# A change to a kernel

A Trainium2 kernel in raw Bass. Each change is traced through the code before it is run; then its result is given, and at the end why.

## The inputs

From the reference program:

~~~python
D_MODEL = 1024
BATCH = 1
SEQ = 1024
DEPTH = 1
CHUNK = 64
HEAD_DIM = 64
A_HEADS = 8
A_KV_HEADS = 2
A_GROUP = A_HEADS // A_KV_HEADS
A_WINDOW = 128
A_WIN_CHUNKS = A_WINDOW // CHUNK
REL_BUCKETS = 32
REL_MAX_DIST = 128
B_HEADS = 4
B_KEY_DIM = 64
B_VAL_DIM = 64
C_HEADS = 4
C_HEAD_DIM = 64
C_GROUPS = 2
C_STATE = 64
C_CONV = 4
D_HEADS = 4
D_QBLOCK = 128
N_BRANCH = 4
A_Q_W = A_HEADS * HEAD_DIM
A_KV_W = A_KV_HEADS * HEAD_DIM
B_K_W = B_HEADS * B_KEY_DIM
B_V_W = B_HEADS * B_VAL_DIM
C_INNER = C_HEADS * C_HEAD_DIM
C_BC_W = C_GROUPS * C_STATE
C_CONV_DIM = C_INNER + 2 * C_BC_W
D_W = D_HEADS * HEAD_DIM
IN_SPLITS = (A_Q_W, A_KV_W, A_KV_W, B_K_W, B_K_W, B_V_W, B_V_W, C_INNER, C_CONV_DIM, C_HEADS, D_W, D_W, D_W, D_HEADS, N_BRANCH * D_MODEL)
D_IN = sum(IN_SPLITS)
N_EXPERTS = 64
N_EXPERT_GROUPS = 8
TOPK_GROUPS = 4
TOP_K = 6
EXPERT_FF = 256
SHARED_FF = 256
ROUTED_SCALE = 2.5
MOE_BLOCK = 128
MOE_BLOCKS_PER_STEP = 8
DEEPNORM_ALPHA = (2.0 * DEPTH) ** 0.25
~~~

The reference program's inputs, by name, type and shape:

~~~text
x: float32 [1, 1024, 1024]
ln_in_g: float32 [1024]
ln_in_b: float32 [1024]
w_in: float32 [1, 1024, 7432]
a_sinks: float32 [1, 8]
rel_bias: float32 [32, 8]
b_lower_bounds: float32 [1, 256]
b_norm_w: float32 [1, 256]
c_conv_w: float32 [1, 4, 512]
c_conv_b: float32 [1, 512]
c_dt_bias: float32 [1, 4]
c_a_log: float32 [1, 4]
c_d_skip: float32 [1, 4]
c_norm_w: float32 [1, 256]
d_f_bias: float32 [1, 4]
w_br_a: float32 [1, 512, 1024]
w_br_b: float32 [1, 256, 1024]
w_br_c: float32 [1, 256, 1024]
w_br_d: float32 [1, 256, 1024]
w_out: float32 [1, 1024, 1024]
ln1_g: float32 [1, 1024]
ln1_b: float32 [1, 1024]
w_router: float32 [1, 1024, 64]
router_bias: float32 [1, 64]
w_exp_gate: float32 [1, 64, 1024, 256]
w_exp_up: float32 [1, 64, 1024, 256]
w_exp_down: float32 [1, 64, 256, 1024]
w_sh_gate: float32 [1, 1024, 256]
w_sh_up: float32 [1, 1024, 256]
w_sh_down: float32 [1, 256, 1024]
ln2_g: float32 [1, 1024]
ln2_b: float32 [1, 1024]
~~~

## The kernel

This version passes the check below. Parts that the changes do not touch are left out, as marked.

~~~python
from contextlib import ExitStack
import numpy as np
import concourse.bass as bass
from concourse import mybir
F32 = mybir.dt.float32
BF16 = mybir.dt.bfloat16
U32 = mybir.dt.uint32
I32 = mybir.dt.int32
ALU = mybir.AluOpType
ACT = mybir.ActivationFunctionType
AX = mybir.AxisListType
P = 128
D = 1024
T = 1024
KT = D // P
NT = T // P
HALF = 512
HD = 64
A_HEADS, A_PAIRS = 8, 4
WIN = 192
SUB = 16
NSUB = P // SUB
NE, TOPK, GROUPS, TOPG = 64, 6, 8, 4
FF = 256
OVER = 47
AHEAD = 1
NB = NE + AHEAD
ALPHA = 2.0 ** 0.25
# ... lines 29 to 35 stand in the diff
CDT, DQ, DK, DV, DF, GATE = 2560, 2564, 2820, 3076, 3332, 3336
HT0 = 0
YT0 = HT0 + KT * T
W0 = YT0 + 10 * T
SLOT = KT * 256
R1 = W0 + 2 * SLOT
R2 = R1 + 8192
R3 = R2 + 8192
WK = R3 + 6400
ARENA = WK + 5400
class Shared:
    pass
class Slot:
    def __init__(self, pieces, units):
        self.pieces, self.units = pieces, units
def bcast(ap, shape):
    return ap.to_broadcast(shape)
def setup(nc, ctx, ins):
    g = Shared()
    g.nc, g.ctx, g.ins = nc, ctx, ins
    def sb(name, shape, dt=F32):
        return ctx.enter_context(nc.sbuf_tensor(name, shape, dt))
    stage_sems = []
    def keep(name):
        return nc.alloc_semaphore(name=name)
    def sem(name):
        stage_sems.append(keep(name))
        return stage_sems[-1]
    def release():
        nc.clear_and_free_semaphores(stage_sems)
        stage_sems.clear()
        nc.all_engine_barrier()
    g.sb, g.sem, g.keep, g.release = sb, sem, keep, release
    g.arena = sb("arena", [P, ARENA])
    def region(at, *dims):
        n = int(np.prod(dims))
        assert at + n <= ARENA
        names = "abcd"[:len(dims)]
        ap = g.arena[:, at:at + n]
        if len(dims) == 1:
            return ap
        kw = {c: d for c, d in zip(names, dims)}
        return ap.rearrange(f"p ({' '.join(names)}) -> p {' '.join(names)}", **kw)
    g.region = region
    g.bank = ctx.enter_context(nc.psum_tensor("banks", [P, 8, HALF], F32))
    g.hT = region(HT0, KT, T)
    g.yT = region(YT0, 10, T)
    g.wslot = [region(W0 + i * SLOT, KT, 256) for i in range(2)]
    g.qA = region(R1, A_PAIRS, T)
    g.kA = region(R1 + 4096, 2, HD + T)
    g.vA = region(R1 + 4096 + 2 * (HD + T), NT, P)
    g.qB = region(R2, 2, T)
    g.fB = region(R2 + 2048, 2, T)
    g.igB = region(R2 + 4096, NT, 512)
    g.cX = region(R3, 4, T + 3)
    g.zC = region(R3 + 4 * (T + 3), NT, 256)
    g.qD = region(R1, 2, T)
    g.kD = region(R1 + 2048, 2, T)
    g.vD = region(R1 + 2048 + 4096, NT, 256)
    g.ident = sb("ident", [P, P])
    g.ident16 = sb("ident16", [P, P], BF16)
    g.neg_below = sb("neg_below", [P, P], BF16)
    g.neg_above = sb("neg_above", [P, P], BF16)
    g.g_in, g.b_in = sb("g_in", [P, KT]), sb("b_in", [P, KT])
    g.rows = sb("rows", [8, T])
    g.tok_rows = sb("tok_rows", [P, NT, 8])
    g.sinks = sb("sinks", [P, A_HEADS])
    g.dskip = sb("dskip", [P, 4])
    g.rowbias, g.rowlog = sb("rowbias", [8, 1]), sb("rowlog", [8, 1])
    g.lbB = sb("lbB", [P, 2])
    g.normB, g.normC = sb("normB", [P, 2]), sb("normC", [P, 2])
    g.convw, g.convb = sb("convw", [P, 4, 4]), sb("convb", [P, 4])
    g.relb, g.onehot = sb("relb", [32, A_HEADS]), region(YT0 + 9 * T, 256)[0:32]
    g.index, g.list, g.flag = sb("index", [P, 4, 4], U32), sb("list", [P, 4, 2]), sb("flag", [P, 1])
    g.row_to, g.pad_row = sb("row_to", [P, 4], U32), sb("pad_row", [P, 1])
    g.row, g.weight = sb("row", [P, 4, 1]), sb("weight", [P, 4])
    g.relwide = region(WK + 3584, A_HEADS, P)[0:32]
    g.const_ready, g.params = keep("const_ready"), keep("params")
    g.proj_ready, g.proj_read = keep("proj_ready"), keep("proj_read")
    g.w_loaded = [keep("w_loaded0"), keep("w_loaded1")]
    return g
def plan_slots(g):
# ... lines 118 to 127 left out
    def plain(dst):
        return lambda act, h, bank: [(dst[:, h * HALF:(h + 1) * HALF], bank)]
    def halves(dst, off):
        return lambda act, h, bank: [
            (dst[0:HD, 0, off + h * HALF:off + (h + 1) * HALF], bank[0:HD]),
            (dst[HD:P, 1, off + h * HALF:off + (h + 1) * HALF], bank[HD:P])]
# ... lines 134 to 157 left out
    g.slots_b = len(S)
# ... lines 159 to 162 left out
    gate_slots(g, 0, GATES_B)
    g.slots_c = len(S)
    gate_slots(g, GATES_B, GATES_B + GATES_C)
    g.slots_d = len(S)
    gate_slots(g, GATES_B + GATES_C, SPILLED, whole_units=False)
# ... lines 168 to 170 left out
    g.first_unit = [sum(len(s.units) for s in S[:n]) for n in range(len(S) + 1)]
    g.gate_unit = [u for u, (n, unit) in enumerate(g.U) if unit[4] is None]
    g.gate_number = {u: v for v, u in enumerate(g.gate_unit)}
    g.gates = g.nc.dram_tensor("gates", [4 * SPILLED, P, HALF], F32, kind="Internal").ap()
    g.spilled = g.keep("spilled")
# ... lines 176 to 182 left out
def load_slot(g, sp, n):
    if n >= 2:
        sp.wait_ge(g.proj_ready, g.first_unit[n - 1])
    for at, src in g.S[n].pieces:
        sp.dma_start(g.wslot[n % 2][:, :, at:at + src.shape[2]], src).then_inc(g.w_loaded[n % 2], 16)
# ... lines 188 to 194 left out
def project_part(g, pe, u, q, banks):
    n, (kind, col, width, at, _) = g.U[u]
    if u == g.first_unit[n] and q == 0:
# ... lines 198 to 201 left out
    if kind == "fm":
        mm = pe.matmul(bank[0:width], w[:, q, col:col + width], g.hT[:, q, at * HALF:(at + 1) * HALF],
# ... lines 204 to 213 left out
def read_unit(g, act, u, banks):
    n, (kind, col, width, at, place) = g.U[u]
    act.wait_ge(g.proj_ready, u + 1)
    bank = proj_bank(g, u, banks)
    for dst, src in place(act, at, bank if kind == "tm" else bank[0:width]):
        ins = act.activation(dst, src, ACT.Copy)
    ins.then_inc(g.proj_read, 1)
def filler(g, pe, first_slot, last_slot):
    parts = [(u, q) for u in range(g.first_unit[first_slot], g.first_unit[last_slot]) for q in range(KT)]
    def fill(n=None):
        n = len(parts) if n is None else n
        for u, q in parts[:n]:
            project_part(g, pe, u, q, (6, 7))
        del parts[:n]
    return fill
def stage_gate(g, act, u, staging):
    v = g.gate_number[u]
    act.wait_ge(g.proj_ready, u + 1)
    if v:
        act.wait_ge(g.spilled, 16 * v)
    act.activation(staging, proj_bank(g, u, (6, 7)), ACT.Copy).then_inc(g.proj_read, 1)
def stager(g, act, first_slot, last_slot, staging):
    units = list(range(g.first_unit[first_slot], g.first_unit[last_slot]))
    done = [0]
    def stage(n=None):
        n = len(units) if n is None else min(n, len(units))
        for u in units[done[0]:n]:
            if u in g.gate_number:
                stage_gate(g, act, u, staging)
            else:
                read_unit(g, act, u, (6, 7))
        done[0] = max(done[0], n)
    return stage
def spill_gates(g, sp, first_slot, last_slot, staging):
    for n in range(first_slot, last_slot):
        for u in range(g.first_unit[n], g.first_unit[n + 1]):
            if u in g.gate_number:
                sp.wait_ge(g.proj_read, u + 1)
                v = g.gate_number[u]
                sp.dma_start(g.gates[v], staging).then_inc(g.spilled, 16)
        load_slot(g, sp, n + 2)
    sp.wait_ge(g.spilled, 16 * (v + 1))
def norm_in_and_project(g):
# ... lines 257 to 275 left out
    n_units = g.first_unit[g.slots_a]
# ... lines 277 to 288 left out
    tok = [[g.hT[:, k, h * HALF:(h + 1) * HALF] for h in range(2)] for k in half]
    t1, t2 = g.region(R2 + 4096, 4, HALF), g.region(R2 + 6144, 4, HALF)
    t3, t4 = g.region(R3 + 2056, 4, HALF), g.region(R3 + 4 * (T + 3), 4, HALF)
    t3_late = g.region(YT0, 4, HALF)
# ... lines 293 to 304 left out
    def kept(n, r):
        a, b = g.block_out[n]
        place = {0: (a, 0), 1: (a, 0), 2: (a, 1), 5: (a, 1), 4: (b, 1), 3: (b, 0), 6: (b, 0)}[r]
        return place[0][:, place[1] * HALF:(place[1] + 1) * HALF]
# ... lines 309 to 318 left out
    with nc.Block() as block:
        @block.sync
        def _(sp):
            for m in range(4):
                sp.dma_start(x[:, m, :], xt[m]).then_inc(x_in[m], 16)
            load_slot(g, sp, 0)
            load_slot(g, sp, 1)
# ... lines 326 to 341 left out
            load_slot(g, sp, 2)
# ... lines 343 to 351 left out
            for n in range(3, g.slots_a + 2):
                if 0 <= n - 2 - g.blocks_from < N:
                    sp.wait_ge(prod, 7 * (n - 1 - g.blocks_from))
                load_slot(g, sp, n)
            sp.wait_ge(bias_in, 48)
        @block.gpsimd
        def _(pool):
# ... lines 359 to 363 left out
            pool.affine_select(out=g.ident[:], in_=g.ident[:], compare_op=ALU.not_equal, fill=1.0, base=0,
                               pattern=[[-1, P]], channel_multiplier=1).then_inc(g.const_ready, 1)
            pool.affine_select(out=g.ident16[:], in_=g.ident16[:], compare_op=ALU.not_equal, fill=1.0, base=0,
                               pattern=[[-1, P]], channel_multiplier=1).then_inc(g.const_ready, 1)
            pool.affine_select(out=g.neg_below[:], in_=g.neg_below[:], compare_op=ALU.is_ge, fill=NEG, base=0,
                               pattern=[[1, P]], channel_multiplier=-1).then_inc(g.const_ready, 1)
            pool.affine_select(out=g.neg_above[:], in_=g.neg_above[:], compare_op=ALU.is_ge, fill=NEG, base=0,
# ... lines 371 to 439 left out
        def _(act):
# ... lines 441 to 446 left out
            def turned(h):
                for k in range(0, KT, 2):
                    i = h * KT + k
                    act.wait_ge(xT_ready, i + 1)
                    act.activation(g.hT[:, k, h * HALF:(h + 1) * HALF], turn_bank(h, k), ACT.Identity,
# ... lines 452 to 457 left out
            for u in range(3):
                read_unit(g, act, u, banks)
            turned(1)
            read_unit(g, act, 3, banks)
# ... lines 462 to 468 left out
            for u in range(4, g.rows_unit):
                read_unit(g, act, u, banks)
# ... lines 471 to 484 left out
            for u in range(g.rows_unit, n_units):
                read_unit(g, act, u, banks)
        @block.vector
        def _(dve):
            def statistics(i):
                now = tile_group(i)
                for m in range(now.start, now.stop):
                    dve.wait_ge(x_in[m], 16)
                    for a in range(2):
                        dve.bn_stats(stats[:, m, a, :], x[:, m, a * HALF:(a + 1) * HALF]).then_inc(stat_done, 1)
# ... lines 495 to 507 left out
            def turned(h):
                for k in range(1, KT, 2):
                    i = h * KT + k
                    dve.wait_ge(xT_ready, i + 1)
                    dve.tensor_scalar(g.hT[:, k, h * HALF:(h + 1) * HALF], turn_bank(h, k),
# ... lines 513 to 693 left out
def mix_a(g):
# ... lines 695 to 712 left out
    def sync(sp):
        for n in range(g.slots_a, g.slots_b):
            load_slot(g, sp, n + 2)
    def tensor(pe):
# ... lines 717 to 749 left out
        fill = filler(g, pe, g.slots_a, g.slots_b)
        pe.wait_ge(masked, 4)
        for i in range(N + 5):
            if i < N:
                score(i)
            fill(1)
            if 2 <= i < N + 2:
                turn(i - 2)
            fill(1)
# ... lines 759 to 762 left out
        fill()
# ... lines 764 to 774 left out
                    in1=g.biasA[:, 4 * h + j, lo(m):], scale=0.125, scalar=g.sinks[:, 4 * h + j:4 * h + j + 1],
                    op0=ALU.add, op1=ALU.max, accum_out=maxA[:, m, h, j:j + 1]).then_inc(rowmax, 1)
            dve.wait_ge(rowmax, 2 * (u + 1))
            dve.tensor_scalar(negA[:, m, :, j], maxA[:, m, :, j], -1.0, None, ALU.mult).then_inc(negmax, 1)
        def turned(u):
            dve.wait_ge(pT_ready, u + 1)
            if u >= 2:
                dve.wait_ge(pv_done, u - 1)
            dve.tensor_copy(probsT[u % 2].rearrange("p a b n -> p (a b n)"),
                            bank[:, 2 + u % 2, :]).then_inc(pT_read, 1)
        def norm(m):
            dve.wait_ge(sink_exp, m + 1)
            dve.tensor_tensor(sumA[:, m], sumA[:, m], sinkA[:, m], ALU.add).then_inc(den_done, 1)
            dve.wait_ge(den_done, m + 1)
            dve.reciprocal(sumA[:, m], sumA[:, m]).then_inc(rden, 1)
            dve.wait_ge(rden, m + 1)
            dve.wait_ge(pv_done, 4 * (m + 1))
            if m:
                dve.wait_ge(yT_ready, m)
            dve.tensor_tensor(y.rearrange("p (h n) -> p h n", h=A_HEADS),
                              bank[:, 4 + m % 2, :].rearrange("p (h n) -> p h n", h=A_HEADS),
                              bcast(sumA[:, m].rearrange("p a b -> p (a b)").unsqueeze(2), [P, A_HEADS, HD]),
                              ALU.mult).then_inc(y_done, 1)
        for i in range(N + 4):
            if i < N:
                row_max(i)
                if i % 4 == 3:
                    m = i // 4
                    dve.wait_ge(negmax, i + 1)
                    dve.tensor_tensor(sinkA[:, m].rearrange("p a b -> p (a b)"), g.sinks[:],
                                      negA[:, m].rearrange("p a b -> p (a b)"), ALU.add).then_inc(sink_gap, 1)
            if 2 <= i < N + 2:
                turned(i - 2)
            if i >= 7 and (i - 7) % 4 == 0:
                norm((i - 7) // 4)
    def scalar(act):
        stage = stager(g, act, g.slots_a, g.slots_b, None)
        for u in range(N + 1):
            if u < N:
                m, j = divmod(u, 4)
                act.wait_ge(negmax, u + 1)
                for h in range(2):
                    p = probs[u % 2][:, h, HD + lo(m):]
                    act.activation(p, p, ACT.Exp, bias=negA[:, m, h, j:j + 1],
                                   accum_out=sumA[:, m, h, j:j + 1]).then_inc(probs_done, 1)
                if j == 3:
                    act.wait_ge(sink_gap, m + 1)
                    act.activation(sinkA[:, m], sinkA[:, m], ACT.Exp).then_inc(sink_exp, 1)
            stage(2 * u // KT)
            if u >= 9 and (u - 9) % 4 == 0:
                m = (u - 9) // 4
                read_yT(act, m)
        for m in range(NT - 2, NT):
            read_yT(act, m)
        stage()
    return mixer(sync, None, tensor, vector, scalar)
def mix_b(g):
    nc, sem, bank = g.nc, g.sem, g.bank
    N = 2 * NT
    key = g.region(YT0 + 6144, 2, T)
    gapsb = [g.region(YT0 + 8192 + 1024 * i, NSUB, P) for i in range(2)]
    o_all = g.region(WK, NT, 256)
    at = WK + 2048
    qz = [g.region(at + 1024 + 256 * i, 2, P) for i in range(2)]
    att = [g.region(at + 1536 + 256 * i, 2, P) for i in range(2)]
    expb = g.region(at + 2048, P)
    qdec = g.region(at + 2176, P)
    kdec = g.region(at + 2304, P)
    kdecT = g.region(at + 2432, P)
    state = g.region(at + 2560, 2, 2, HD)
    qgap = g.region(at + 2816, NSUB, SUB)
    sq = g.region(YT0 + 8192, NT, 256)
    ss = g.sb("ssB", [P, NT, 4])
    (cleared, gap, gap_min, gap_exp, kf, qg, qg_min,
     qg_exp, qz_done, expb_done, qdec_done, klast, kdec_done, att_ready, att_read, att_cut, kT_ready, kT_read, o_ready,
     o_read, u_ready, st_done, gt, tail, sse, ssq, n1, yT_ready, yT_read) = [
        sem("b_" + n) for n in (
            "cleared gap gap_min gap_exp kf qg qg_min "
            "qg_exp qz expb qdec klast kdec att_ready att_read att_cut kT_ready kT_read o_ready "
            "o_read u_ready state gt tail sse ssq n1 yT_ready yT_read").split()]
# ... lines 855 to 862 stand in the diff
    def mids(j, m):
        return g.fB[:, j, m * P + SUB // 2 - 1:(m + 1) * P:SUB]
    def cut(pool, u):
        pool.wait_ge(att_read, u + 1)
# ... lines 867 to 873 stand in the diff
            b = tile(g.fB[:, j, :], m)
            if u >= 2:
                pool.wait_ge(att_ready, u - 1)
            pool.tensor_tensor(gapsb[u % 2], bcast(mids(j, m).unsqueeze(2), [P, NSUB, P]),
                               bcast(b.unsqueeze(1), [P, NSUB, P]), ALU.subtract).then_inc(gap, 1)
        for u in range(2):
            subtract(u)
        pool.wait_ge(g.a_yT_read, NT)
        for i in range(2):
            pool.memset(qz[i], 0.0).then_inc(cleared, 1)
        pool.memset(state, 0.0).then_inc(cleared, 1)
        pool.wait_ge(cleared, 3)
        for u in range(N):
            if u >= 2:
                subtract(u)
            if u >= 1:
                cut(pool, u - 1)
        cut(pool, N - 1)
# ... lines 892 to 901 stand in the diff
            act.activation(gapsb[u % 2], gapsb[u % 2], ACT.Exp).then_inc(gap_exp, 1)
            act.wait_ge(qg_min, u + 1)
            act.activation(qgap, qgap, ACT.Exp).then_inc(qg_exp, 1)
        exps(0)
        read_beside()
        for u in range(N):
            m, j = divmod(u, 2)
            b, k = tile(g.fB[:, j, :], m), u % 2
            if u:
                act.wait_ge(st_done, 2 * u)
            act.activation(expb, b, ACT.Exp).then_inc(expb_done, 1)
            if u:
                act.wait_ge(kT_ready, u)
            act.activation(kdec, b, ACT.Exp, bias=b[:, P - 1:P], scale=-1.0).then_inc(klast, 1)
            act.wait_ge(att_ready, u + 1)
            if u >= 2:
                act.wait_ge(o_ready, u - 1)
            act.activation(att[k], bank[:, k, 0:256].rearrange("p (h n) -> p h n", h=2),
                           ACT.Copy).then_inc(att_read, 1)
            act.wait_ge(kT_ready, u + 1)
            if u:
                act.wait_ge(u_ready, u)
            act.activation(kdecT, bank[:, 2, 0:P], ACT.Copy).then_inc(kT_read, 1)
            if u + 1 < N:
                exps(u + 1)
            read_beside()
            if j:
                act.wait_ge(o_ready, u + 1)
                act.activation(o_all[:, m, :], bank[:, 3 + m % 2, 0:256], ACT.Copy).then_inc(o_read, 1)
        act.wait_ge(kdec_done, N)
        act.wait_ge(g.proj_read, g.first_unit[g.slots_b])
        act.activation(gt_buf, g_in, ACT.Tanh, scale=0.5).then_inc(gt, 1)
        read_beside()
        act.wait_ge(sse, 1)
        act.activation(ss[:], ss[:], ACT.Sqrt).then_inc(ssq, 1)
        read_beside()
        for m in range(NT):
            act.wait_ge(yT_ready, m + 1)
            for j in range(2):
                ins = act.activation(tile(g.yT[:, 4 + j, :], m), bank[:, m % 2, j * P:(j + 1) * P], ACT.Copy,
                                     scale=g.normB[:, j:j + 1])
            ins.then_inc(yT_read, 1)
        read_beside(len(beside))
    def vector(dve):
        dve.wait_ge(cleared, 3)
        def factors(u):
            m, j = divmod(u, 2)
            k = u % 2
            b, q, kk = tile(g.fB[:, j, :], m), tile(g.qB[:, j, :], m), tile(key[:, j, :], m)
            if u:
                dve.wait_ge(qz_done, 2 * u)
            dve.tensor_tensor(qgap, b.rearrange("p (i s) -> p i s", i=NSUB),
                              bcast(mids(j, m).unsqueeze(2), [P, NSUB, SUB]), ALU.subtract).then_inc(qg, 1)
            dve.wait_ge(gap, u + 1)
            dve.tensor_scalar(gapsb[k], gapsb[k], CLAMP, None, ALU.min).then_inc(gap_min, 1)
            dve.wait_ge(qg, u + 1)
            dve.tensor_scalar(qgap, qgap, CLAMP, None, ALU.min).then_inc(qg_min, 1)
            dve.wait_ge(gap_exp, u + 1)
            dve.tensor_tensor(gapsb[k], gapsb[k], bcast(kk.unsqueeze(1), [P, NSUB, P]), ALU.mult).then_inc(kf, 1)
            dve.wait_ge(qg_exp, u + 1)
            if u >= 2:
                dve.wait_ge(att_ready, u - 1)
            qf = qgap.rearrange("p i s -> p (i s)")
            dve.tensor_tensor(qz[k][0:HD, 0, :], qf[0:HD], q[0:HD], ALU.mult).then_inc(qz_done, 1)
            dve.tensor_tensor(qz[k][HD:P, 1, :], qf[HD:P], q[HD:P], ALU.mult).then_inc(qz_done, 1)
        factors(0)
        for u in range(N):
            m, j = divmod(u, 2)
            q, kk = tile(g.qB[:, j, :], m), tile(key[:, j, :], m)
            dve.wait_ge(expb_done, u + 1)
            if u:
                dve.wait_ge(o_ready, u)
            dve.tensor_tensor(qdec, expb, q, ALU.mult).then_inc(qdec_done, 1)
            dve.wait_ge(klast, u + 1)
            dve.tensor_tensor(kdec, kdec, kk, ALU.mult).then_inc(kdec_done, 1)
            if u + 1 < N:
                factors(u + 1)
            dve.wait_ge(u_ready, u + 1)
            dve.wait_ge(o_ready, u + 1)
            dve.wait_ge(qdec_done, u + 1)
            for h in range(2):
                r = slice(h * HD, (h + 1) * HD)
                dve.scalar_tensor_tensor(out=state[r, j, h, :], in0=state[r, j, h, :], scalar=expb[r, P - 1:P],
                                         in1=bank[r, 5, h * HD:(h + 1) * HD],
                                         op0=ALU.mult, op1=ALU.add).then_inc(st_done, 1)
        dve.wait_ge(o_read, NT)
        dve.wait_ge(kf, N)
        dve.tensor_tensor(sq, o_all, o_all, ALU.mult).then_inc(tail, 1)
        dve.wait_ge(tail, 1)
        dve.tensor_reduce(ss[:].rearrange("p m h -> p (m h)"),
                          sq.rearrange("p m (h n) -> p (m h) n", h=4), AX.X, ALU.add).then_inc(tail, 1)
        dve.wait_ge(tail, 2)
        dve.tensor_scalar(ss[:], ss[:], 1.0 / HD, RMS_EPS, ALU.mult, ALU.add).then_inc(sse, 1)
        dve.wait_ge(gt, 1)
        dve.scalar_tensor_tensor(out=gt_buf, in0=gt_buf, scalar=1.0, in1=g_in,
                                 op0=ALU.add, op1=ALU.mult).then_inc(tail, 1)
        dve.wait_ge(tail, 3)
        dve.scalar_tensor_tensor(out=o_all, in0=o_all, scalar=0.5, in1=gt_buf,
                                 op0=ALU.mult, op1=ALU.mult).then_inc(tail, 1)
        dve.wait_ge(ssq, 1)
        dve.reciprocal(ss[:], ss[:]).then_inc(tail, 1)
        dve.wait_ge(tail, 5)
        for m in range(NT):
            o = o_all[:, m, :].rearrange("p (h n) -> p h n", h=4)
            dve.tensor_tensor(o, o, bcast(ss[:, m, :].unsqueeze(2), [P, 4, HD]), ALU.mult).then_inc(n1, 1)
    def tensor(pe):
        fill = filler(g, pe, g.slots_b, g.slots_c)
        fill(10)
        pe.wait_ge(g.a_yT_read, NT)
        pe.wait_ge(g.proj_read, g.first_unit[g.slots_b])
        pe.wait_ge(cleared, 3)
        def scores(u):
            if u >= 2:
                pe.wait_ge(att_read, u - 1)
            pe.wait_ge(kf, u + 1)
            pe.wait_ge(qz_done, 2 * u + 2)
            out = bank[:, u % 2, 0:256].rearrange("p (h n) -> p h n", h=2)
            for i in range(NSUB):
                s = slice(i * SUB, (i + 1) * SUB)
                mm = pe.matmul(out[0:s.stop, :, s], gapsb[u % 2][:, i, 0:s.stop], qz[u % 2][:, :, s],
                               start=True, stop=True)
            mm.then_inc(att_ready, 1)
        def turn_key(u):
            pe.wait_ge(kdec_done, u + 1)
            if u:
                pe.wait_ge(kT_read, u)
            pe.transpose(bank[:, 2, 0:P], kdec, g.ident[:]).then_inc(kT_ready, 1)
        def outputs(u):
            m, j = divmod(u, 2)
            if j == 0 and m >= 2:
                pe.wait_ge(o_read, m - 1)
            pe.wait_ge(qdec_done, u + 1)
            if u:
                pe.wait_ge(st_done, 2 * u)
            out = bank[:, 3 + m % 2, j * P:(j + 1) * P]
            pe.matmul(out, qdec, state[:, j].rearrange("p h n -> p (h n)"), start=True, stop=True,
                      skip_group_check=True)
            pe.wait_ge(att_cut, u + 1)
            for h in range(2):
                c = (2 * j + h) * HD
                mm = pe.matmul(out[:, h * HD:(h + 1) * HD], att[u % 2][:, h, :], g.igB[:, m, c:c + HD],
                               start=False, stop=True, skip_group_check=True)
            mm.then_inc(o_ready, 1)
        def state_sum(u):
            m, j = divmod(u, 2)
            pe.wait_ge(kT_read, u + 1)
            if u:
                pe.wait_ge(st_done, 2 * u)
# ... lines 1050 to 1063 stand in the diff
                pe.wait_ge(yT_read, m - 1)
            for j in range(2):
                mm = pe.transpose(bank[:, m % 2, j * P:(j + 1) * P], o_all[:, m, j * P:(j + 1) * P], g.ident[:])
            mm.then_inc(yT_ready, 1)
            fill(1)
        fill()
    return mixer(sync, gpsimd, tensor, vector, scalar)
def mix_c(g):
    nc, sem, bank = g.nc, g.sem, g.bank
    xc = g.region(R2, 4, T)
    th = g.region(R2 + 4096, 4, T)
    cz = g.region(R2 + 4096, 2, T)
    o_all = g.region(YT0 + 8192, NT, 256)
    at = WK
    sp_rows, dec_rows, ab = g.region(at, T)[0:8], g.rows[:], g.region(at + 1024, T)[0:8]
    keep = g.region(at + 2048, T)[0:8]
    cols = g.region(at + 1024, NT, 2, 8)
    tm = g.region(at + 1152, 384)
    xdt, xdec = g.region(at + 1536, 256), g.region(at + 1792, 256)
    E = g.region(at + 2048, 4, P)
    att = g.region(at + 2560, 4, P)
    eb = g.region(at + 3072, 2, P)
    cdec = g.region(at + 3328, 2, P)
    state = g.region(at + 3584, 4, HD)
    skip = g.region(at + 3840, 256)
    sel = g.region(at + 4096, 256).bitcast(BF16).rearrange("p (h n) -> p h n", h=4)
    sel2 = g.region(at + 4352, P).bitcast(BF16).rearrange("p (h n) -> p h n", h=2)
    third = (slice(0, 8), slice(32, 40), slice(64, 72))
    pieces = g.region(R3, HALF).bitcast(BF16)
    middle, left = g.region(R3 + HALF, HALF).bitcast(BF16)[0:8], g.region(R3 + 1027, T)[0:8]
    neglog = g.sb("neglog", [8, 1])
    neg_row = g.sb("neg_row", [8, 1])[:]
    ss = g.sb("ssC", [P, NT, 2])
    names = ("z0 z1 z2 z3 z4 nl rowsd keepd summed split sel colsT colsr conv tanh silu cpad clear tmT tmr xdt "
             "rowsb eb0 CB E eb att cdec xdec y u st skip yr gt s1 s2 sq ss sse ssq ssr n1 yT yTr").split()
    s = {n: sem("c_" + n) for n in names}
    g.c_yT_read, g.c_squared = s["yTr"], s["ss"]
    z_all = g.region(R3 + 4 * (T + 3), 2048)
    gt_buf = g.region(R3, NT, 256)
    def tile(ap, m):
        return ap[:, m * P:(m + 1) * P]
    staging = g.region(WK + 4864, HALF)
    def sync(sp):
# ... lines 1107 to 1113 stand in the diff
        pool.memset(state, 0.0).then_inc(s["clear"], 1)
        pool.memset(sel[0:96], 0.0).then_inc(s["split"], 1)
        pool.memset(sel2[0:96], 0.0).then_inc(s["split"], 1)
        pool.wait_ge(s["conv"], 8)
        pool.memset(pieces[0:96], 0.0).then_inc(s["split"], 1)
        pool.wait_ge(s["summed"], 1)
        pool.wait_ge(s["split"], 3)
        pool.tensor_copy(pieces[third[0]], dec_rows).then_inc(s["split"], 1)
        pool.wait_ge(s["split"], 4)
        pool.tensor_tensor(left, dec_rows, pieces[third[0]], ALU.subtract).then_inc(s["split"], 1)
        pool.wait_ge(s["split"], 5)
        pool.tensor_copy(middle, left).then_inc(s["split"], 1)
        pool.wait_ge(s["split"], 6)
        pool.tensor_copy(pieces[third[1]], middle).then_inc(s["split"], 1)
        pool.wait_ge(s["split"], 7)
        pool.tensor_tensor(pieces[third[2]], left, middle, ALU.subtract).then_inc(s["split"], 1)
        pool.wait_ge(s["split"], 8)
        pool.wait_ge(s["silu"], 3)
        pool.wait_ge(s["clear"], 1)
        pool.memset(cz, 0.0).then_inc(s["clear"], 1)
        for m in range(NT):
            pool.wait_ge(s["tmr"], m + 1)
            if m:
                pool.wait_ge(s["yr"], m)
            pool.tensor_tensor(skip.rearrange("p (h n) -> p h n", h=4),
                               tm[:, 0:256].rearrange("p (h n) -> p h n", h=4),
                               bcast(g.dskip[:].unsqueeze(2), [P, 4, HD]), ALU.mult).then_inc(s["skip"], 1)
    def scalar(act):
        stage = stager(g, act, g.slots_c, g.slots_d, staging)
        act.activation(neglog[:], g.rowlog[:], ACT.Exp).then_inc(s["nl"], 1)
        act.wait_ge(s["z1"], 1)
        act.activation(ab, g.rows[:], ACT.Abs).then_inc(s["z2"], 1)
        act.wait_ge(s["z2"], 1)
        act.activation(ab, ab, ACT.Exp, scale=-1.0).then_inc(s["z2"], 1)
        act.wait_ge(s["z2"], 2)
        act.activation(ab, ab, ACT.Ln, bias=1.0).then_inc(s["z2"], 1)
        def tanh(i):
            act.wait_ge(s["conv"], 4 * (i + 1))
            act.activation(th[:, i, :], xc[:, i, :], ACT.Tanh).then_inc(s["tanh"], 1)
        stage(1)
        for i in range(3):
            tanh(i)
        stage(2)
        tanh(3)
        act.wait_ge(s["colsT"], 1)
        act.activation(cols[:, :, 0, :], bank[:, 5, 0:128].rearrange("p (m a r) -> p m a r", m=NT, a=2)[:, :, 0, :],
                       ACT.Copy).then_inc(s["colsr"], 1)
        act.activation(cols[:, :, 1, :], bank[:, 5, 0:128].rearrange("p (m a r) -> p m a r", m=NT, a=2)[:, :, 1, :],
                       ACT.Copy, scale=-1.0).then_inc(s["colsr"], 1)
        act.wait_ge(s["colsr"], 2)
        stage(4)
        for m in range(NT):
            act.wait_ge(s["tmT"], m + 1)
            if m:
                act.wait_ge(s["u"], m)
                act.wait_ge(s["skip"], m)
                act.wait_ge(s["xdt"], m)
            act.activation(tm, bank[:, 0, 0:384], ACT.Copy).then_inc(s["tmr"], 1)
            act.wait_ge(s["rowsb"], m + 1)
            if m:
                act.wait_ge(s["att"], m)
                act.wait_ge(s["xdec"], m)
            for h in range(4):
                act.activation(E[:, h, :], bank[:, 1, h * P:(h + 1) * P], ACT.Exp,
                               bias=cols[:, m, 1, h:h + 1]).then_inc(s["E"], 1)
            act.wait_ge(s["eb0"], m + 1)
            if m:
                act.wait_ge(s["cdec"], m)
                act.wait_ge(s["st"], 4 * m)
            act.activation(eb, bank[:, 2, 0:256].rearrange("p (r n) -> p r n", r=2), ACT.Exp).then_inc(s["eb"], 1)
            stage((40 + 4 * m) // 8)
        stage(9)
        act.wait_ge(g.proj_read, g.first_unit[g.slots_c])
        act.activation(gt_buf, g.zC, ACT.Tanh, scale=0.5).then_inc(s["gt"], 1)
        act.wait_ge(s["sse"], 1)
        act.activation(ss[:], ss[:], ACT.Sqrt).then_inc(s["ssq"], 1)
        stage(10)
        for m in range(NT):
            act.wait_ge(s["yT"], m + 1)
            for j in range(2):
# ... lines 1194 to 1197 left out
    def vector(dve):
# ... lines 1199 to 1213 left out
        dve.wait_ge(g.proj_read, g.first_unit[g.slots_b])
# ... lines 1215 to 1296 left out
    def tensor(pe):
        fill = filler(g, pe, g.slots_c, g.slots_d)
        fill(22)
# ... lines 1300 to 1305 left out
        fill(14)
# ... lines 1307 to 1311 left out
        for m in range(NT):
# ... lines 1313 to 1331 left out
            fill(1)
# ... lines 1333 to 1336 left out
            fill(2)
# ... lines 1338 to 1353 left out
            fill(1)
            pe.wait_ge(s["xdec"], m + 1)
            pe.matmul(bank[:, 5, 0:256], tm[:, 256:384], xdec, start=True, stop=True).then_inc(s["u"], 1)
        fill(20)
        for m in range(NT):
# ... lines 1359 to 1364 left out
            fill(1)
        fill()
    return mixer(sync, gpsimd, tensor, vector, scalar)
def mix_d(g):
# ... lines 1369 to 1386 left out
    gate = 4 * (SPILLED - GATES_D)
    half = slice(0, 4), slice(4, 8)
    tok = [[g.hT[:, k, h * HALF:(h + 1) * HALF] for h in range(2)] for k in half]
    t1, t2 = g.region(R3 + 2056, 4, HALF), g.region(R2 + 3072, 4, HALF)
    t3, t4 = g.region(R2 + 5120, 4, HALF), g.region(R3 + 4 * (T + 3), 4, HALF)
    mixed = [[g.region(a, 4, P) for a in at] for at in ((R3, R3 + 512, R3 + 1024), (R2, R2 + 512, WK + 4352))]
    kept = [g.region(a, HALF) for a in (R2 + 7168, R2 + 7680, R3 + 1536, WK + 4864)]
# ... lines 1394 to 1401 left out
    def sync(sp):
# ... lines 1403 to 1410 left out
        for n in range(GATES_D):
            v = gate + 4 * n
            sp.wait_ge(s["joined"], 3 * (first + n) + 1)
            sp.dma_start(g.gates[v], kept[0]).then_inc(g.spilled, 16)
            sp.wait_ge(s["crossed"], first + n + 1)
            sp.dma_start(g.gates[v + 3], kept[2]).then_inc(g.spilled, 16)
            sp.wait_ge(s["joined"], 3 * (first + n) + 3)
            sp.dma_start(g.gates[v + 1], kept[1]).then_inc(g.spilled, 16)
            sp.wait_ge(s["copied"], 4 * (first + n) + 4)
            sp.dma_start(g.gates[v + 2], kept[3]).then_inc(g.spilled, 16)
# ... lines 1421 to 1425 left out
    def gpsimd(pool):
# ... lines 1427 to 1441 left out
        for n in range(GATES_D):
# ... lines 1443 to 1445 left out
            if n + 2 < GATES_D:
                pool.wait_ge(s["crossed"], first + n + 1)
                mix_weights(n + 2)
    def gate_part(pe, n, r, k):
# ... lines 1450 to 1454 left out
        if k == 0:
            if r == 0:
                loaded(pe, n)
                pe.wait_ge(*((s["joined"], 3 * (first + n)) if n else (g.proj_read, g.first_unit[g.slots_d] - 1)))
            elif r == 1:
                pe.wait_ge(*((s["copied"], 4 * (first + n)) if n else (g.proj_read, g.first_unit[g.slots_d])))
# ... lines 1461 to 1471 left out
    def tensor(pe):
        parts = [(n, r, k) for n in range(GATES_D) for r in range(7) for k in range(4)]
        def fill(count, point):
            for n, r, k in parts[:count]:
                gate_part(pe, n, r, k)
            del parts[:count]
            done[point] = 7 * GATES_D - (len(parts) + 3) // 4
        fill(16, "start")
        pe.wait_ge(g.c_yT_read, NT)
        def score(t):
# ... lines 1482 to 1485 left out
            for a in range(0, n, HALF):
                z = min(n, a + HALF)
                for e in range(2):
                    pe.matmul(bank[:, 2 * e + a // HALF, 0:z - a], g.qD[rows_of(e), c, i * P:n],
# ... lines 1490 to 1493 left out
        def turn(t):
            n = t // 2 + 1
            for k, tiles in enumerate(groups(t)):
                if k:
                    fill(2, ("turn", t, k))
# ... lines 1499 to 1518 left out
        for t in range(N):
            left = len(parts) // (N - t)
            score(t)
            fill(4, ("score", t))
            fill(4, ("weigh", t))
            turn(t)
            fill(max(left - 8 - 2 * (len(groups(t)) - 1), 2) if t + 1 < N else len(parts), ("values", t))
            values(t)
    def vector(dve):
# ... lines 1528 to 1536 left out
        def join(point):
            for x in range(joined[0], done[point]):
                n, r = divmod(x, 7)
                if r in (1, 3, 5):
                    dve.wait_ge(s["prod"], 7 * first + x + 1)
                    if r == 3:
                        dve.wait_ge(g.spilled, 16 * (gate + 4 * n))
# ... lines 1544 to 1585 left out
    def scalar(act):
        copied = [0]
        def copy(point):
            for x in range(copied[0], done[point]):
                n, r = divmod(x, 7)
                if r % 2 == 0:
                    act.wait_ge(s["prod"], 7 * first + x + 1)
                    if r == 0:
                        act.wait_ge(g.spilled, 16 * (gate + 4 * n))
# ... lines 1595 to 1618 left out
def merge(g):
# ... lines 1620 to 1622 left out
    unit = {v: g.first_unit[g.slots_merge] + v - S for v in range(S, N)}
    order = sorted(range(N), key=lambda v: (v + 0.5) / S if v < S else (v - S) / (N - S))
    wbr, merged = g.region(WBR, 10, D), g.region(MERGED, KT, T)
    sig = [g.region(WOUT + KT * D + HALF * i, HALF) for i in range(3)]
# ... lines 1627 to 1637 left out
    with nc.Block() as block:
        @block.sync
        def _(sp):
# ... lines 1641 to 1643 left out
            for p, v in enumerate(order):
                if p == 0:
                    sp.wait_ge(g.spilled, 16 * S)
# ... lines 1647 to 1654 left out
        def _(pe):
# ... lines 1656 to 1658 left out
            for p, v in enumerate(order):
# ... lines 1660 to 1665 left out
                for k in tiles[b]:
                    mm = pe.matmul(bank[:, 4 + p % 2, :], wbr[:, k, j * P:(j + 1) * P],
                                   g.yT[:, k, h * HALF:(h + 1) * HALF],
# ... lines 1669 to 1695 left out
        def _(pool):
            begun = set()
            pool.wait_ge(g.spilled, 16 * S)
            for p, v in enumerate(order):
                j, b, h = place(v)
                pool.wait_ge(s["prod"], p + 1)
                dst = merged[:, j, h * HALF:(h + 1) * HALF]
# ... lines 1703 to 1714 left out
def norm_and_route(g, w):
# ... lines 1716 to 1724 left out
    at = LISTS
# ... lines 1726 to 1739 left out
    at = SHARED + 8704
# ... lines 1741 to 1743 left out
    before, ones = take(P // 2).bitcast(BF16), take(P // 2).bitcast(BF16)
# ... lines 1745 to 1803 left out
    def tensor(pe, lists):
        def mix(m, h):
            if m >= 2:
                pe.wait_ge(s["sum"], m)
            for k in range(KT):
                if m == 0 and h == 0 and k == WOUT_K:
                    pe.wait_ge(s["wout"], 16 * (KT - WOUT_K))
                mm = pe.matmul(bank[:, mix_bank(m) + h, :], merged[:, k, m * P:(m + 1) * P], wout[k][:, h * HALF:(h + 1) * HALF],
# ... lines 1812 to 1862 left out
        def down(m):
# ... lines 1864 to 1866 left out
            for h in range(2):
                for k in range(2):
                    mm = pe.matmul(bank[:, 6 + h, :], hidT[:, k, :], wdn[:, k, h * HALF:(h + 1) * HALF],
# ... lines 1870 to 1913 left out
    def vector(dve, select, index, turned_first):
# ... lines 1915 to 1919 left out
        def norm(m):
# ... lines 1921 to 1926 left out
            for h in range(2):
                dve.bn_stats(stats[:, h, :], z[:, h * HALF:(h + 1) * HALF]).then_inc(s["st"], 1)
# ... lines 1929 to 2084 left out
    def gpsimd(pool, gather):
# ... lines 2086 to 2097 left out
        pool.affine_select(out=before, in_=before, compare_op=ALU.is_gt, fill=0.0, base=0,
# ... lines 2099 to 2136 left out
def load_expert(g, sp, e, slot=None, sems=None):
    slot = e % 4 if slot is None else slot
    s = (sems or g.exp_in)[slot]
    at = RING[slot]
# ... lines 2141 to 2144 left out
def experts(g):
# ... lines 2146 to 2187 left out
    with nc.Block() as block:
# ... lines 2189 to 2274 left out
        def _(dve):
# ... lines 2276 to 2310 left out
            def result(i, c):
# ... lines 2312 to 2315 left out
                dve.tensor_scalar(w.y[c % 2][:, HALF:], bank[:, 5, :], g.weight[:, c % 4:c % 4 + 1], None,
                                  ALU.mult).then_inc(s["yb"], 1)
            def rest_result(n):
                dve.wait_ge(v["free"], n)
                dve.wait_ge(v["down"], n)
                dve.tensor_scalar(w.y[0][:, HALF:], bank[:, 5, :], g.weight[:, 0:1], None,
# ... lines 2322 to 2387 left out
        def _(act):
# ... lines 2389 to 2396 left out
            def result(i, c):
# ... lines 2398 to 2401 left out
                act.activation(w.y[c % 2][:, 0:HALF], bank[:, 4, :], ACT.Copy,
                               scale=g.weight[:, c % 4:c % 4 + 1]).then_inc(s["ya"], 1)
            def rest_result(n):
                act.wait_ge(v["free"], n)
                act.wait_ge(v["down"], n)
                act.activation(w.y[0][:, 0:HALF], bank[:, 4, :], ACT.Copy, scale=g.weight[:, 0:1]).then_inc(v["ya"], 1)
# ... lines 2408 to 2476 left out
    at = [0]
# ... lines 2478 to 2542 left out
def down_products(g, pe, hidT, slot):
    _, wdn = expert_weights(g, slot)
    for h in range(2):
        for k in range(2):
            mm = pe.matmul(g.bank[:, 4 + h, :], hidT[:, k, :], wdn[:, k, h * HALF:(h + 1) * HALF],
# ... lines 2548 to 2551 left out
def finish(g, ended):
# ... lines 2553 to 2555 left out
    at = RING[0]
# ... lines 2557 to 2575 left out
    def vector(dve):
        def first_tile():
            dve.wait_ge(sum_in[0], 16)
            for h in range(2):
                dve.bn_stats(stats[:, h, :], z[:, 0, h * HALF:(h + 1) * HALF]).then_inc(s["st"], 1)
# ... lines 2581 to 2672 left out
~~~

## The check

Each version is built for the chip and then run in the instruction-level simulator with its race detector on. The run must end, and the outputs must be finite and agree with the reference within bounds. A version can fail by a data race, a semaphore race, a deadlock, NaN or inf, wrong values, a read of memory that it has not written, or a refusal by the build. The simulator fills memory that was never written with NaN and refuses most reads of bytes that still belong to an earlier tile.

## Change 1, to the kernel above

~~~diff
--- before.py
+++ after.py
@@ -29,7 +29,7 @@
 ROUTED_SCALE = 2.5
 LN_EPS, RMS_EPS = 1e-5, 1e-6
 NEG = -1e30
-GATES_B, GATES_C, GATES_D = 1, 3, 11
+GATES_B, GATES_C, GATES_D = 0, 3, 12
 SPILLED = GATES_B + GATES_C + GATES_D
 CLAMP = 80.0
 AQ, AK, AV, BQ, BF, BI, BG, CZ, CX, CB = 0, 512, 640, 768, 1024, 1280, 1536, 1792, 2048, 2304
@@ -855,8 +855,6 @@
     g.b_yT_read = yT_read
     g_in = g.igB[:, :, 256:512]
     gt_buf = g.region(YT0 + 6144, NT, 256)
-    staging = g.region(at, HALF)
-    gates_from = g.first_unit[g.slots_c - GATES_B]
     beside = list(range(g.first_unit[g.slots_b], g.first_unit[g.slots_c]))
     def tile(ap, m):
         return ap[:, m * P:(m + 1) * P]
@@ -867,7 +865,8 @@
         pool.affine_select(out=att[u % 2], in_=att[u % 2], compare_op=ALU.is_ge, fill=0.0, base=0,
                            pattern=[[0, 2], [1, P]], channel_multiplier=-1).then_inc(att_cut, 1)
     def sync(sp):
-        spill_gates(g, sp, g.slots_b, g.slots_c, staging)
+        for n in range(g.slots_b, g.slots_c):
+            load_slot(g, sp, n + 2)
     def gpsimd(pool):
         def subtract(u):
             m, j = divmod(u, 2)
@@ -892,10 +891,7 @@
     def scalar(act):
         def read_beside(n=1):
             for u in beside[:n]:
-                if u < gates_from:
-                    read_unit(g, act, u, (6, 7))
-                else:
-                    stage_gate(g, act, u, staging)
+                read_unit(g, act, u, (6, 7))
             del beside[:n]
         def exps(u):
             act.wait_ge(gap_min, u + 1)
@@ -1050,14 +1046,14 @@
             pe.matmul(bank[:, 5, 0:P], kdecT, g.igB[:, m, j * P:(j + 1) * P],
                       start=True, stop=True).then_inc(u_ready, 1)
         for u in range(N):
-            fill(4)
+            fill(2)
             scores(u)
             turn_key(u)
             fill(1)
             state_sum(u)
             fill(3)
             outputs(u)
-        fill(16)
+        fill(14)
         for m in range(NT):
             pe.wait_ge(n1, m + 1)
             if m >= 2:
@@ -1107,7 +1103,6 @@
         spill_gates(g, sp, g.slots_c, g.slots_d, staging)
     def gpsimd(pool):
         pool.wait_ge(g.b_yT_read, NT)
-        pool.wait_ge(g.spilled, 16 * 4 * GATES_B)
         pool.memset(keep, 1.0).then_inc(s["keepd"], 1)
         pool.wait_ge(s["keepd"], 1)
         pool.memset(keep[0:4, 0:T:P], 0.0).then_inc(s["keepd"], 1)
~~~

### Trace

1. The hunks, in order:
 - Constants: `GATES_B` 1→0, `GATES_D` 11→12. `SPILLED` stays 15, so `g.gates` keeps 60 blocks. Slot and unit indices after `slots_b` shift.
 - mix_b: `staging` (WK+2048, 512 words) and `gates_from` are removed.
 - mix_b `sync`: `spill_gates` becomes a bare `load_slot(g, sp, n + 2)` loop. Touches `wslot`, `w_loaded`, `proj_ready`, `spilled`.
 - mix_b `read_beside`: always `read_unit`. Touches banks 6 and 7 and `proj_read`.
 - mix_b `tensor`: `fill(4)`→`fill(2)` per trip, `fill(16)`→`fill(14)`. Touches banks 6 and 7 and `proj_ready`.
 - mix_c `gpsimd`: the wait on `g.spilled` at `16 * 4 * GATES_B` is removed.

2. Constants. `gate_slots(g, 0, GATES_B)` now covers an empty range, and the next call starts at 0. Gates therefore number from v=0 in mix_c. GATES_C=3 gives 12 gate units if each gate has four blocks, as `4 * SPILLED` sizes it. In mix_d `gate = 4 * (15 - 12) = 12`, up from 16 - 0 = 4·4 = 16 before. `sp.wait_ge(g.spilled, 16 * (v + 1))` ends mix_c at 16·12, which matches the first mix_d wait, `16 * (gate + 4 * n)` at n=0. The body of `gate_slots` and several mix_d lines are left out. The parity of `slots_d` flips, and whether mix_d relies on it cannot be read here.

3. Staging in mix_c. Can the first gate write land on live data, now that `if v:` skips the spill wait at v=0? The staging area is WK+4864..5376, and mix_b's `qgap` lies at WK+2048+2816 = WK+4864. ACT reaches mix_c only after its own `act.wait_ge(yT_ready, m + 1)` for m=7. PE increments that after `n1`, which DVE increments after all its `qgap` products, and PE waited on those through `qz_done`. The overlap is ordered. With v=0 there is no earlier DMA from that staging area to wait for.

4. mix_b `sync`. Each load still goes through `sp.wait_ge(g.proj_ready, g.first_unit[n - 1])`, so slot n+2 overwrites its buffer only after slot n's units are complete. The removed spill needed the old staging, which nothing writes now. The removed Pool wait would have been for the value 0, and it protected a staging area that overlapped `keep` at WK+2048. mix_b still writes nearby bytes there, but `pool.wait_ge(g.b_yT_read, NT)` stands before the memset.

5. `read_beside`. With the gate slot gone, every unit in `beside` should carry a place, so `read_unit` applies. Slicing an emptied list is harmless at the tail.

6. Fill totals. The new schedule supplies 10 + 16·(2+1+3) + 14 + 8 = 128 parts, then `fill()`. The old one supplied 10 + 16·8 + 16 + 8 = 162. One gate of four units is 32 parts, so the reduction looks matched to the removed work: 128 parts are 16 units. The exact list is in lines left out, but mix_c's use of `g.zC` after `proj_read` reaches `first_unit[g.slots_c]` suggests at least four units.

7. Does ACT's rate of reading still suit the PE rate? ACT reads unit 0 before the loop and one more in each trip: `read_beside()` in trip u reads unit u+1. That needs `proj_ready` to cover u+2 units of this stage, which is 8(u+2) = 16+8u parts (KT=8 parts per unit). ACT calls it before it goes to trip u+1. The `parts` list and `beside` start at the same unit, `first_unit[slots_b]`.

8. Old PE counts in trip u: 14+8u before `scores(u)`, 15+8u before `state_sum(u)`, 18+8u before `outputs(u)`. ACT needs 16+8u, and it has already given `kT_read` u+1 by then. PE therefore always reached the count within the same trip.

9. New PE counts in trip u: 12+6u before `scores(u)`, 13+6u after `turn_key(u)`, 16+6u after `state_sum(u)`.
 - Before the loop ACT needs 8, and `fill(10)` gives it.
 - Trip 0: ACT needs 16. PE has 16 after `state_sum(0)`, which needs `kT_read` 1, already given. It proceeds.
 - Trip 1: ACT needs 24. PE has 22 before `outputs(1)`. Does `outputs(1)` need ACT's later work? It waits for `qdec_done` 2, `st_done` 2 and `att_cut` 2. `att_cut` follows `att_read` 2, given earlier in ACT's trip 1, and DVE's `qdec` needed `expb_done` 2, also given. PE passes on to trip 2, where `fill(2)` brings it to 24. ACT goes on.
 - Trip 2: ACT needs 32. PE ends trip 2 with 28. In trip 3 `fill(2)` gives 30, two short.

10. Can PE get past 30 while ACT stands in trip 2? `scores(3)` needs `att_read` 2, `kf` 4 and `qz_done` 8. ACT issued `exps(3)` before this `read_beside()`, so those can be met. Next `turn_key(3)` executes `pe.wait_ge(kdec_done, u + 1)`, that is 4. DVE's fourth `kdec` product is behind `dve.wait_ge(expb_done, u + 1)` and `dve.wait_ge(klast, u + 1)`, both 4. Those fourth increments come from `act.activation(expb, ...)` and `act.activation(kdec, ...)` in ACT's trip 3.

11. ACT is held at `act.wait_ge(g.proj_ready, u + 1)` for the fourth unit of the stage. Its completing part is number 32, issued in the fills after `turn_key(3)`. The Trainium skill's PSUM page gives ScalarE a strict FIFO queue, so ACT's trip-3 activations cannot go round the held read. PE matmuls likewise stay in program order. The cycle is PE → DVE → ACT → PE.

12. Could hidden lines break it? Only another source of `proj_ready`, or fewer than four units in `beside`, would. `filler` is the only printed producer in this stage, and the fill totals point to 16 units.

13. Weighed: the removed spills and staging leave the memory ordering closed. The slower fill no longer keeps up with one unit read per trip, which is met early in mix_b on every schedule. The mix_d parity question comes later and stays open. The forecast is a deadlock in the fourth trip of mix_b.

Verdict before the run: it deadlocks (chance of passing: 4 in 100).

### Result

The version deadlocked.

~~~text
DeadlockException: Deadlock detected!
simulate(): machine quiescent with 20 timeline(s) still parked — deadlock:
  core 0 I-1016: parked on SemWait { wait: SyncWait { sync_type: semaphore, id: 102, ant_name: Some("proj_ready"), wait_mode: sem_ge_imm, wait_value: Some(18), wait_reg: None }, receive_overhead_ns: 0 }
  core 0 I-1200: parked on SemWait { wait: SyncWait { sync_type: semaphore, id: 181, ant_name: Some("b_att_read"), wait_mode: sem_ge_imm, wait_value: Some(4), wait_reg: None }, receive_overhead_ns: 35 }
  core 0 I-2173: parked on SemWait { wait: SyncWait { sync_type: semaphore, id: 179, ant_name: Some("b_kdec"), wait_mode: sem_ge_imm, wait_value: Some(4), wait_reg: None }, receive_overhead_ns: 12 }
[cut]
~~~

## Trying a fix

Steps 9 to 11 found it. `b_kdec` at 4 is PE's `turn_key(3)`; `b_att_read` at 4 is Pool's `cut(3)`. `proj_ready` at 18 is likely ACT's unit read or SP's slot load; the message is cut. The fault is `fill(2)`; PE needs eight parts a trip again.

~~~diff
--- before.py
+++ after.py
@@ -1047,5 +1047,5 @@
                       start=True, stop=True).then_inc(u_ready, 1)
         for u in range(N):
-            fill(2)
+            fill(4)
             scores(u)
             turn_key(u)
~~~

With eight parts a trip PE holds 16+8u before `outputs(u)` has to wait on anything later, which is what ACT's read needs. The likely 16 units then follow the passing schedule; once the list is empty, further `fill` calls do nothing, so `fill(14)` may stay. What remains is hidden behind this fault: one slot fewer before mix_d flips slot parity, and twelve gates there rest on left-out lines. Passing is more likely than not. Chance of passing: 70 in 100.

The patched version passed the check.

The run confirms that mix_b no longer locks and that nothing later fails under the check; the patched version was not run on a chip. It is a cure that gives up the slower in-loop fill. `fill(14)` stays, likely on an empty list: 10 + 16·8 = 138 exceeds the guessed 128 parts. The sentence "PE holds 16+8u before `outputs(u)`", written for this fix before its run, is false: PE holds 18+8u there, and ACT needs 16+8u.

## Why change 1 failed

The rule is in the code's waits: a unit's last part must be issued before PE reaches a wait that only ACT's next trip can satisfy. In the first kernel the 18+8u parts before `outputs(u)` kept this. The Trainium skill's PSUM page gives ScalarE a strict FIFO queue, and its hang page lists unsatisfiable semaphore waits as a cause, so a chip would hang too (not run).

The trace in hindsight. The forecast was right, and steps 9 to 11 decided it.

Step 2 is false where it says 12 is "up from 16": `gate` falls, from 4·(15 − 11) = 16 to 4·(15 − 12) = 12.

Steps 5, 6 and 12 rested on left-out slot tables: that every unit carries a place, and that there are 16 units. The finished build settles the first, since `read_unit` calls `place` for every unit in `beside`. The runs leave the second open. The mix_d parity doubt of step 2 is eased by the pass of the patched version in the simulator, which keeps the new gate constants.

To carry over. When a change lowers the filler parts issued per trip, recount parts against the units the consumer reads in each trip, and check whether the producer can reach the missing parts without the consumer's next trip.
